# A change to a kernel

A Trainium2 kernel in Tile. Each change is traced through the code before it is run; then its result is given, and at the end why.

## The inputs

From the reference program:

~~~python
D_MODEL = 2048
BATCH = 1
SEQ = 256
DEPTH = 2
N_A_LAYERS = DEPTH // 2
N_B_LAYERS = DEPTH - N_A_LAYERS
CONV_WIDTH = 31
N_HEADS = 16
HEAD_DIM = D_MODEL // N_HEADS
D_FF = -(-(8 * D_MODEL) // (3 * 256)) * 256
BRANCHES = ((128, 1), (512, 4), (2048, 16))
BLOCK = 128
RMS_EPS = 1e-6
LN_EPS = 1e-5
kernel_name = "yoco_conformer_dilated_alibi"
_drawn_inputs = setup_inputs
def setup_inputs(seed: int = 0) -> dict:
    key = jax.random.key(seed)
    ks = jax.random.split(key, 24)
    D, F, W = D_MODEL, D_FF, CONV_WIDTH
    def dense(k, shape, fan_in):
        return jax.random.normal(k, shape, jnp.float32) * (fan_in ** -0.5)
    def gain(k, shape):
        return 1.0 + 0.02 * jax.random.normal(k, shape, jnp.float32)
    def bias(k, shape):
        return 0.02 * jax.random.normal(k, shape, jnp.float32)
    return {
        "x": jax.random.normal(ks[0], (BATCH, SEQ, D), jnp.float32),
        "a_norm_g": gain(ks[1], (N_A_LAYERS, D)),
        "conv_w1": dense(ks[2], (N_A_LAYERS, D, 2 * D), D),
        "conv_b1": bias(ks[3], (N_A_LAYERS, 2 * D)),
        "conv_dw": dense(ks[4], (N_A_LAYERS, W, D), W),
        "conv_dw_b": bias(ks[5], (N_A_LAYERS, D)),
        "conv_ln_g": gain(ks[6], (N_A_LAYERS, D)),
        "conv_ln_b": bias(ks[7], (N_A_LAYERS, D)),
        "conv_w2": dense(ks[8], (N_A_LAYERS, D, D), D),
        "conv_b2": bias(ks[9], (N_A_LAYERS, D)),
        "kv_norm_g": gain(ks[10], (D,)),
        "w_k": dense(ks[11], (D, D), D),
        "w_v": dense(ks[12], (D, D), D),
        "b_norm_g": gain(ks[13], (N_B_LAYERS, D)),
        "w_q": dense(ks[14], (N_B_LAYERS, D, D), D),
        "w_o": dense(ks[15], (N_B_LAYERS, D, D), D),
        "ffn_norm_g": gain(ks[16], (DEPTH, D)),
        "ffn_w_gate": dense(ks[17], (DEPTH, D, F), D),
        "ffn_w_up": dense(ks[18], (DEPTH, D, F), D),
        "ffn_w_down": dense(ks[19], (DEPTH, F, D), F),
        "final_norm_g": gain(ks[20], (D,)),
    }
def setup_inputs(seed=0):
    import zlib
    import numpy as np
    out = dict(_drawn_inputs(seed))
    spreads = {}
    factors = {'a_norm_g': 3.868,
     'conv_b1': 3.753,
     'conv_ln_g': 3.528,
     'conv_ln_b': 4.124,
     'kv_norm_g': 7.289,
     'b_norm_g': 8.0,
     'ffn_norm_g': 3.105,
     'final_norm_g': 2.864}
    for name, (base, spread) in spreads.items():
        noise = np.random.default_rng([zlib.crc32(name.encode()), seed]).standard_normal(out[name].shape)
        drawn = base * np.exp(spread * noise) if base else spread * noise
        out[name] = __import__('jax').numpy.asarray(drawn.astype(out[name].dtype))
    for name, factor in factors.items():
        out[name] = (out[name] * factor).astype(out[name].dtype)
    return out
~~~

## The kernel

This version passes the check below. Lines that stand in the diff are not repeated here, as marked.

~~~python
# ... lines 1 to 4 stand in the diff
from concourse import mybir
from concourse._compat import with_exitstack
F32 = mybir.dt.float32
F32R = mybir.dt.float32r
AF = mybir.ActivationFunctionType
ALU = mybir.AluOpType
AX = mybir.AxisListType
PSUM = bass.MemoryType.PSUM
P = 128
D = 2048
S = 256
DT = D // P
F = 5632
FT = F // P
NH = 16
TAPS = 31
PAD = TAPS - 1
RMS_EPS = 1e-6
LN_EPS = 1e-5
# ... lines 24 to 39 stand in the diff
    c[:, C_ONES:C_ONES + P] = 1.0 / D
    c[:, C_ID:C_ID + P] = np.eye(P, dtype=np.float32)
    c[:, C_EPS:C_EPS + 2] = RMS_EPS, LN_EPS
    p = np.arange(P)[:, None]
    k = np.arange(P)[None, :]
    for i, (qo, ko) in enumerate(((0, 0), (P, 0), (P, P))):
        dist = (p + qo) - (k + ko)
        cnt = np.zeros((P, P), np.float32)
        for window, dil in BRANCHES:
            cnt += (dist >= 0) & (dist % dil == 0) & (dist <= window)
        c[:, C_DIST + i * P:C_DIST + (i + 1) * P] = np.where(cnt > 0, dist, 1e30)
        c[:, C_CNT + i * P:C_CNT + (i + 1) * P] = cnt
    return c
def _bc(ap, n):
    return ap.unsqueeze(1).broadcast_to([ap.shape[0], n, ap.shape[1]])
@with_exitstack
def trunk(ctx: ExitStack, tc: tile.TileContext, xT, vec, const, w1, w2, wk, wv, wq, wo, wg0, wu0, wd0, wg1, wu1, wd1, out):
    nc = tc.nc
    cp = ctx.enter_context(tc.tile_pool(name="cp", bufs=1))
# ... lines 59 to 69 stand in the diff
    distm = cst[:, C_DIST:C_DIST + 3 * P]
    cnt = cst[:, C_CNT:C_CNT + 3 * P]
    def v(name, i, n=1):
# ... lines 73 to 363 stand in the diff
    }
def kernel(**inputs):
    import concourse.bacc as bacc
    from concourse.bass_utils import run_bass_kernel_spmd
    arrays = _layout(**{n: np.asarray(a) for n, a in inputs.items()})
    nc = bacc.Bacc("TRN2", target_bir_lowering=False, num_devices=1)
    args = [nc.dram_tensor(n, a.shape, mybir.dt.from_np(a.dtype), kind="ExternalInput").ap() for n, a in arrays.items()]
    o = nc.dram_tensor("out", (P, DT, S), F32, kind="ExternalOutput").ap()
    with tile.TileContext(nc) as tc:
        trunk(tc, *args, o)
    r = run_bass_kernel_spmd(nc, [arrays], core_ids=[0])
    got = r.results[0]["out"]
    return np.ascontiguousarray(got.transpose(2, 1, 0)).reshape(1, S, D)
~~~

## The check

Each version is built for the chip and then run in the instruction-level simulator with its race detector on. The run must end, and the outputs must be finite and agree with the reference within bounds. A version can fail by a data race, a semaphore race, a deadlock, NaN or inf, wrong values, a read of memory that it has not written, or a refusal by the build. The simulator fills memory that was never written with NaN and refuses most reads of bytes that still belong to an earlier tile. Tile gives a tile its slot at its first write; tiles of one tag take their slots in the order in which the code first writes them, while other ready work may be reordered; a deadlock over slots is found when the kernel is built.

## Change 1, to the kernel above

~~~diff
--- before.py
+++ after.py
@@ -1,4 +1,4 @@
-from contextlib import ExitStack
+from contextlib import ExitStack, nullcontext
 import numpy as np
 import concourse.bass as bass
 import concourse.tile as tile
@@ -24,16 +24,18 @@
 SCALE = P ** -0.5
 SLOPES = [2.0 ** (-8.0 * (h + 1) / NH) for h in range(NH)]
 BRANCHES = ((128, 1), (512, 4), (2048, 16))
-GK = 2
-NB = 512
-POOL_TAPS = 4
+GK, NB = 4, 256
+GKV, NBV = 2, 512
+RAW, AHEAD = 4, 2
+NATIVE = 4
+TAPS_OF = [(6, 0)] * 14 + [(7, 0), (3, 18)]
 _VEC = {}
 _NV = 0
 for _n, _w in (("a_g", DT), ("b1", 2 * DT), ("dw", DT * TAPS), ("dw_b", DT), ("ln_g", DT), ("ln_b", DT),
                ("b2", DT), ("kv_g", DT), ("b_g", DT), ("f0_g", DT), ("f1_g", DT), ("fin_g", DT)):
     _VEC[_n] = _NV
     _NV += _w
-C_ONES, C_ID, C_DIST, C_CNT, C_EPS = 0, P, 2 * P, 5 * P, 8 * P
+C_ONES, C_EPS, C_ID, C_DIST, C_CNT = 0, P, P + 2, 2 * P + 2, 5 * P + 2
 _NC = 8 * P + 2
 def _constants():
     c = np.zeros((P, _NC), np.float32)
@@ -59,11 +61,9 @@
     rp = ctx.enter_context(tc.tile_pool(name="rp", bufs=1))
     wp = ctx.enter_context(tc.tile_pool(name="wp", bufs=1))
     sp = ctx.enter_context(tc.tile_pool(name="sp", bufs=2))
-    ps = ctx.enter_context(tc.tile_pool(name="ps", bufs=4, space=PSUM))
     cst = cp.tile([P, _NC], F32, name="cst")
     vecs = cp.tile([P, _NV], F32, name="vecs")
-    nc.scalar.dma_start(vecs, vec)
-    nc.scalar.dma_start(cst, const)
+    nc.scalar.dma_start(vecs[:, 0:3 * DT], vec[:, 0:3 * DT])
     ones = cst[:, C_ONES:C_ONES + P]
     ident = cst[:, C_ID:C_ID + P]
     rms_eps, ln_eps = cst[:, C_EPS:C_EPS + 1], cst[:, C_EPS + 1:C_EPS + 2]
@@ -73,291 +73,444 @@
         o = _VEC[name] + i
         return vecs[:, o:o + n]
     hT = rp.tile([P, DT, S], F32, name="hT")
-    def wblock(w, c, g, lo_engine):
-        raw = wp.tile([P, GK, NB], F32, name="raw", bufs=4)
-        nc.sync.dma_start(raw, w[c, g].rearrange("p (k n) -> p k n", k=GK))
-        hi = wp.tile([P, GK, NB], F32R, name="whi", bufs=3)
-        lo = wp.tile([P, GK, NB], F32R, name="wlo", bufs=3)
-        nc.scalar.copy(hi, raw)
-        lo_engine.tensor_tensor(out=lo, in0=raw, in1=hi.bitcast(F32), op=ALU.subtract)
-        return hi, lo
-    def scratch(pool, name, bufs):
-        return pool.tile([P, 2, S], F32, name=name, bufs=bufs)
-    def ps_pair(tag="pp"):
-        return ps.tile([P, 2, S], F32, name=tag, bufs=4)
-    def project(w, c, kt_n, xh, xl, lo_engine=nc.vector):
-        banks = [ps_pair(), ps_pair()]
+    def new_x(pool, name, n=DT):
+        return pool.tile([P, n, 2, S], F32R, name=name)
+    blocks = []
+    def plan(w, u, kt_n, gk=GK):
+        blocks.extend((w, u, g, gk) for g in range(kt_n // gk))
+    for u in range(DT):
+        plan(w1, u, DT)
+    for u in range(DT // 2):
+        plan(w2, u, DT)
+    for wg, wu, wd in ((wg0, wu0, wd0), (wg1, wu1, wd1)):
+        for u in range(FT // 2):
+            plan(wg, u, DT)
+            plan(wu, u, DT)
+        for u in range(DT // 2):
+            plan(wd, u, FT)
+        if wd is wd0:
+            for c in range(D // NBV):
+                plan(wv, c, DT, GKV)
+            for w in (wk, wq, wo):
+                for u in range(DT // 2):
+                    plan(w, u, DT)
+    ready = []
+    used = [0]
+    conv_pool = []
+    def emit_block():
+        i = len(ready)
+        w, u, g, gk = blocks[i]
+        shape = [P, gk, GK * NB // gk]
+        native = NATIVE if w is w1 and g == 0 else 0
+        if native:
+            raw = conv_pool[0].tile(shape, F32, name="rawn", bufs=2)
+        else:
+            raw = wp.tile(shape, F32, name="raw", bufs=RAW)
+        hi = lo = None
+        if native < gk:
+            hi = wp.tile(shape, F32R, name="whi", bufs=AHEAD + 1)
+            lo = wp.tile(shape, F32R, name="wlo", bufs=AHEAD + 1)
+        src = w[u, g].rearrange("p (k n) -> p k n", k=gk)
+        step = gk if i >= DT // GK else 1 if i == 0 else 2
+        for s in range(0, gk, step):
+            if i < DT // GK:
+                load_x(GK * g + s, step)
+            part = slice(s, s + step)
+            nc.sync.dma_start(raw[:, part, :], src[:, part, :])
+            part = slice(max(s, native), s + step)
+            if part.start < part.stop:
+                nc.scalar.copy(hi[:, part, :], raw[:, part, :])
+                eng = nc.gpsimd if (w is w1 and i >= 6) or (w is w2 and u == 0) else nc.vector
+                eng.tensor_tensor(out=lo[:, part, :], in0=raw[:, part, :], in1=hi[:, part, :].bitcast(F32), op=ALU.subtract)
+        ready.append((raw, hi, lo))
+        if i == DT // GK - 1:
+            x_loaded()
+    def next_block(w, u, g):
+        i = used[0]
+        used[0] += 1
+        assert blocks[i][:3] == (w, u, g)
+        while len(ready) < min(len(blocks), i + 1 + AHEAD):
+            emit_block()
+        return ready[i]
+    queue = []
+    def later(n, fn):
+        queue.append([n, fn])
+    def tick():
+        for e in queue:
+            e[0] -= 1
+        for e in [e for e in queue if e[0] < 0]:
+            queue.remove(e)
+            e[1]()
+    def flush():
+        while queue:
+            tick()
+    psum = []
+    def bank2():
+        return psum[-1].tile([P, 2, 2, S], F32, name="pp", bufs=2)
+    def aux(shape):
+        return psum[-1].tile(shape, F32, name="aux", bufs=4 if len(psum) > 1 else 5)
+    def project(w, u, kt_n, x, xf=None):
+        bk = psum[-1].tile([P, 2, S], F32, name="pp", bufs=3) if xf is not None else bank2()
         for g in range(kt_n // GK):
-            hi, lo = wblock(w, c, g, lo_engine)
+            raw, hi, lo = next_block(w, u, g)
             for j in range(GK):
                 kt = g * GK + j
-                for m in range(4):
-                    o = banks[m // 2][:, m % 2, :]
+                first, last = kt == 0, kt == kt_n - 1
+                for m in range(2):
                     ws = slice(m * P, (m + 1) * P)
-                    first, last = kt == 0 and m % 2 == 0, kt == kt_n - 1
-                    sk = True
-                    nc.tensor.matmul(o, hi[:, j, ws], xh(kt), start=first, stop=False, skip_group_check=sk)
-                    nc.tensor.matmul(o, hi[:, j, ws], xl(kt), start=False, stop=False, skip_group_check=sk)
-                    nc.tensor.matmul(o, lo[:, j, ws], xh(kt), start=False, stop=last, skip_group_check=sk)
-        return banks
-    def project_nat(w, c, kt_n, xh, xl):
-        banks = [ps_pair(), ps_pair()]
-        for g in range(kt_n // GK):
-            hi, lo = wblock(w, c, g, nc.vector)
-            for j in range(GK):
-                kt = g * GK + j
+                    if xf is not None:
+                        if kt < NATIVE:
+                            passes = ((raw, xf[:, j, :]),)
+                        else:
+                            passes = ((hi, x[:, kt, 0, :]), (hi, x[:, kt, 1, :]), (lo, x[:, kt, 0, :]))
+                        for i, (a, b) in enumerate(passes):
+                            nc.tensor.matmul(bk[:, m, :], a[:, j, ws], b, start=first and m == 0 and i == 0,
+                                             stop=last and i == len(passes) - 1, skip_group_check=True)
+                    else:
+                        nc.tensor.matmul(bk[:, m, :, :], hi[:, j, ws], x[:, kt, :, :], start=first, stop=False, skip_group_check=True)
+                        nc.tensor.matmul(bk[:, m, 0, :], lo[:, j, ws], x[:, kt, 0, :], start=False, stop=last, skip_group_check=True)
+            tick()
+        return bk
+    def project_nat(w, c, x):
+        bk = bank2()
+        for g in range(DT // GKV):
+            raw, hi, lo = next_block(w, c, g)
+            for j in range(GKV):
+                kt = g * GKV + j
                 for t in range(2):
-                    o = banks[t].rearrange("p a b -> p (a b)")
-                    tsl = slice(t * P, (t + 1) * P)
-                    first, last = kt == 0, kt == kt_n - 1
-                    nc.tensor.matmul(o, xh(kt)[:, tsl], hi[:, j, :], start=first, stop=False)
-                    nc.tensor.matmul(o, xh(kt)[:, tsl], lo[:, j, :], start=False, stop=False)
-                    nc.tensor.matmul(o, xl(kt)[:, tsl], hi[:, j, :], start=False, stop=last)
-        return banks
-    def split_scaled(xh, xl, src, g):
-        nc.scalar.activation(xh, src, AF.Identity, scale=g)
-        nc.vector.scalar_tensor_tensor(out=xl, in0=src, scalar=g, in1=xh.bitcast(F32), op0=ALU.mult, op1=ALU.subtract)
+                    o = bk[:, t, :, :].rearrange("p a b -> p (a b)")
+                    ts = slice(t * P, (t + 1) * P)
+                    first, last = kt == 0, kt == DT - 1
+                    nc.tensor.matmul(o, x[:, kt, 0, ts], hi[:, j, :], start=first, stop=False)
+                    nc.tensor.matmul(o, x[:, kt, 0, ts], lo[:, j, :], start=False, stop=False)
+                    nc.tensor.matmul(o, x[:, kt, 1, ts], hi[:, j, :], start=False, stop=last)
+            tick()
+        return bk
+    def collect(bk, pool, name, bufs):
+        t = pool.tile([P, 2, S], F32, name=name, bufs=bufs)
+        nc.scalar.copy(t, bk[:, :, 1, :])
+        nc.vector.tensor_tensor(out=t, in0=bk[:, :, 0, :], in1=t, op=ALU.add)
+        return t
+    def split_scaled(x, i, g):
+        nc.scalar.activation(x[:, i, 0, :], hT[:, i, :], AF.Identity, scale=g)
+        nc.vector.scalar_tensor_tensor(out=x[:, i, 1, :], in0=hT[:, i, :], scalar=g, in1=x[:, i, 0, :].bitcast(F32),
+                                       op0=ALU.mult, op1=ALU.subtract)
     class Norm:
         def __init__(self):
             self.acc = sp.tile([P, 2, S], F32, name="sqacc", bufs=2)
             self.n = 0
-        def add(self, pair):
-            if self.n == 0:
-                nc.scalar.activation(self.acc, pair, AF.Square)
+        def add(self, pair, square=nc.scalar, add=nc.gpsimd):
+            sq = sp.tile([P, 2, S], F32, name="sq") if self.n else self.acc
+            if square is nc.scalar:
+                nc.scalar.activation(sq, pair, AF.Square)
             else:
-                sq = scratch(sp, "sq", 2)
-                nc.scalar.activation(sq, pair, AF.Square)
-                nc.gpsimd.tensor_tensor(out=self.acc, in0=self.acc, in1=sq, op=ALU.add)
+                square.tensor_tensor(out=sq, in0=pair, in1=pair, op=ALU.mult)
+            if self.n:
+                add.tensor_tensor(out=self.acc, in0=self.acc, in1=sq, op=ALU.add)
             self.n += 1
-        def rstd2(self):
-            st = ps_pair("aux")
+        def rstd(self):
+            st = aux([P, S])
             for i in range(2):
-                nc.tensor.matmul(st[:, 0, :], ones, self.acc[:, i, :], start=i == 0, stop=i == 1)
-            r = sp.tile([P, 2, S], F32, name="rstd")
-            for i in range(2):
-                nc.scalar.activation(r[:, i, :], st[:, 0, :], AF.Sqrt, bias=rms_eps)
+                nc.tensor.matmul(st, ones, self.acc[:, i, :], start=i == 0, stop=i == 1)
+            r = sp.tile([P, S], F32, name="rstd")
+            nc.scalar.activation(r, st, AF.Sqrt, bias=rms_eps)
             nc.vector.reciprocal(r, r)
-            return r
+            self.r = r
         def rstd_nat(self):
-            st = ps_pair("aux")
+            st = aux([P, 2])
             for t in range(2):
                 for i in range(2):
-                    nc.tensor.matmul(st[:, t, 0:1], self.acc[:, i, t * P:(t + 1) * P], ones[:, 0:1], start=i == 0, stop=i == 1)
+                    nc.tensor.matmul(st[:, t:t + 1], self.acc[:, i, t * P:(t + 1) * P], ones[:, 0:1], start=i == 0, stop=i == 1)
             r = sp.tile([P, 2], F32, name="rstdn")
-            nc.scalar.activation(r, st[:, :, 0], AF.Sqrt, bias=rms_eps)
+            nc.scalar.activation(r, st, AF.Sqrt, bias=rms_eps)
             nc.vector.reciprocal(r, r)
-            return r
-    def residual(banks, c, bias, g, xh, xl, norm):
-        for b in range(2):
-            ft = 4 * c + 2 * b
-            if bias is None:
-                nc.vector.tensor_tensor(out=hT[:, ft:ft + 2, :], in0=banks[b], in1=hT[:, ft:ft + 2, :], op=ALU.add)
-            else:
-                for i in range(2):
-                    nc.vector.scalar_tensor_tensor(out=hT[:, ft + i, :], in0=banks[b][:, i, :], scalar=v(bias, ft + i),
-                                                   in1=hT[:, ft + i, :], op0=ALU.add, op1=ALU.add)
-            norm.add(hT[:, ft:ft + 2, :])
-            if xh is not None:
-                for i in range(2):
-                    split_scaled(xh[:, ft + i, :], xl[:, ft + i, :], hT[:, ft + i, :], v(g, ft + i))
-    def new_act(pool, name, n=DT):
-        return pool.tile([P, n, S], F32R, name=name + "h"), pool.tile([P, n, S], F32R, name=name + "l")
-    def at(x):
-        return lambda kt: x[:, kt, :]
-    ah, al = new_act(rp, "a")
+            self.rn = r
+    def residual(bk, u, bias, norm):
+        h2 = hT[:, 2 * u:2 * u + 2, :]
+        if bias is None:
+            nc.vector.tensor_tensor(out=h2, in0=bk[:, :, 0, :], in1=h2, op=ALU.add)
+        else:
+            for i in range(2):
+                nc.vector.scalar_tensor_tensor(out=h2[:, i, :], in0=bk[:, i, 0, :], scalar=v(bias, 2 * u + i), in1=h2[:, i, :],
+                                               op0=ALU.add, op1=ALU.add)
+        nc.vector.tensor_tensor(out=h2, in0=bk[:, :, 1, :], in1=h2, op=ALU.add)
+        norm.add(h2)
+    def out_proj(w, kt_n, x, bias, g):
+        nx = new_x(rp, "x")
+        norm = Norm()
+        for u in range(DT // 2):
+            residual(project(w, u, kt_n, x), u, bias, norm)
+            for i in (2 * u, 2 * u + 1):
+                split_scaled(nx, i, v(g, i))
+        return nx, norm
+    x = new_x(rp, "x")
     norm = Norm()
-    for i in range(4):
-        nc.sync.dma_start(hT[:, 4 * i:4 * i + 4, :], xT[:, 4 * i:4 * i + 4, :])
-        for j in range(4):
-            split_scaled(ah[:, 4 * i + j, :], al[:, 4 * i + j, :], hT[:, 4 * i + j, :], v("a_g", 4 * i + j))
-        for j in range(2):
-            norm.add(hT[:, 4 * i + 2 * j:4 * i + 2 * j + 2, :])
     with tc.tile_pool(name="cv", bufs=1) as cv:
+        conv_psum = ExitStack()
+        psum.append(conv_psum.enter_context(tc.tile_pool(name="psc", bufs=1, space=PSUM)))
+        conv_pool.append(cv)
         up = cv.tile([P, DT, PAD + S], F32, name="up")
         nc.gpsimd.memset(up[:, :, 0:PAD], 0.0)
+        warm = cv.tile([P, 1], F32, name="warm")
+        nc.scalar.activation(warm, up[:, 0, 0:1], AF.Identity)
         cT = cv.tile([P, DT, S], F32, name="cT")
-        rstd = None
-        for u in range(8):
-            banks = project(w1, u, DT, at(ah), at(al), nc.gpsimd)
-            if rstd is None:
-                rstd = norm.rstd2()
-            tg, ta = (scratch(cv, "t", 4) for _ in range(2))
-            nc.vector.tensor_tensor(out=tg, in0=banks[0], in1=rstd, op=ALU.mult)
-            nc.vector.tensor_tensor(out=ta, in0=banks[1], in1=rstd, op=ALU.mult)
-            for i in range(2):
-                j = 2 * u + i
-                nc.scalar.activation(tg[:, i, :], tg[:, i, :], AF.Sigmoid, bias=v("b1", DT + j))
-                nc.vector.scalar_tensor_tensor(out=up[:, j, PAD:], in0=ta[:, i, :], scalar=v("b1", j), in1=tg[:, i, :],
-                                               op0=ALU.add, op1=ALU.mult)
-            accv = [ps_pair("aux")[:, 0, :] for _ in range(2)]
-            accp = [cv.tile([P, S], F32, name="accp", bufs=4) for _ in range(2)]
-            for i in range(2):
-                j = 2 * u + i
-                nc.scalar.activation(accv[i], up[:, j, 0:S], AF.Identity, bias=v("dw_b", j), scale=v("dw", j * TAPS))
-            for k in range(1, TAPS):
-                for i in range(2):
-                    j = 2 * u + i
-                    win, wk_ = up[:, j, k:k + S], v("dw", j * TAPS + k)
-                    if k > TAPS - 1 - POOL_TAPS:
-                        dst = accp[i] if k == TAPS - POOL_TAPS else cv.tile([P, S], F32, name="prod", bufs=4)
-                        nc.scalar.activation(dst, win, AF.Identity, scale=wk_)
-                        if k > TAPS - POOL_TAPS:
-                            nc.gpsimd.tensor_tensor(out=accp[i], in0=accp[i], in1=dst, op=ALU.add)
+        xf = cv.tile([P, NATIVE, S], F32, name="xf")
+        def load_x(kt, n):
+            nc.sync.dma_start(hT[:, kt:kt + n, :], xT[:, kt:kt + n, :])
+            for j in range(kt, kt + n):
+                if j < NATIVE:
+                    nc.vector.tensor_scalar(out=xf[:, j, :], in0=hT[:, j, :], scalar1=v("a_g", j), scalar2=None, op0=ALU.mult)
+                else:
+                    split_scaled(x, j, v("a_g", j))
+        def x_loaded():
+            nc.sync.dma_start(cst, const)
+            nc.sync.dma_start(vecs[:, 3 * DT:], vec[:, 3 * DT:])
+            for j in range(0, DT, 2):
+                norm.add(hT[:, j:j + 2, :], *((nc.gpsimd, nc.gpsimd) if j < DT // 2 else (nc.scalar, nc.vector)))
+        shift = None
+        def glu(bk, j):
+            nc.vector.tensor_tensor(out=bk, in0=bk, in1=_bc(norm.r, 2), op=ALU.mult)
+            gate = cv.tile([P, S], F32, name="gate", bufs=2)
+            nc.scalar.activation(gate, bk[:, 0, :], AF.Sigmoid, bias=v("b1", DT + j))
+            nc.vector.scalar_tensor_tensor(out=up[:, j, PAD:], in0=bk[:, 1, :], scalar=v("b1", j), in1=gate, op0=ALU.add, op1=ALU.mult)
+        diag = cv.tile([P, 2 * DT * S // P, P], F32, name="diag", tag="z")
+        first_diag = {}
+        for j in range(DT):
+            first_diag[j] = sum(n for _, n in TAPS_OF[:j])
+        def set_diag(j):
+            for k in range(TAPS_OF[j][1]):
+                nc.scalar.activation(diag[:, first_diag[j] + k, :], ident, AF.Copy, scale=v("dw", j * TAPS + k))
+        def conv(j):
+            n_pool, n_pe = TAPS_OF[j]
+            n_vec = TAPS - n_pool - n_pe
+            acc = [aux([P, S]) for _ in range(3 if n_pe else 2)]
+            parts = []
+            leaves = 0
+            def tap(k):
+                return up[:, j, k:k + S], v("dw", j * TAPS + k)
+            def on_pe():
+                for k in range(n_pe):
+                    nc.tensor.matmul(acc[2], diag[:, first_diag[j] + k, :], tap(k)[0], start=k == 0, stop=k == n_pe - 1)
+            def on_vector(k, i):
+                win, w = tap(k)
+                if i < 2:
+                    nc.scalar.activation(acc[i], win, AF.Copy, scale=w)
+                else:
+                    nc.vector.scalar_tensor_tensor(out=acc[i % 2], in0=win, scalar=w, in1=acc[i % 2], op0=ALU.mult, op1=ALU.add)
+            def products(lo, hi):
+                for k in range(lo, hi):
+                    if k % 4 == 0:
+                        parts.append(cv.tile([P, 4, S], F32, name="prod", bufs=3))
+                    dst = parts[-1][:, k % 4, :]
+                    if k == n_pool:
+                        nc.scalar.activation(dst, shift, AF.Copy, scale=-1.0)
                     else:
-                        nc.vector.scalar_tensor_tensor(out=accv[i], in0=win, scalar=wk_, in1=accv[i], op0=ALU.mult, op1=ALU.add)
-            for i in range(2):
-                nc.vector.tensor_tensor(out=cT[:, 2 * u + i, :], in0=accv[i], in1=accp[i], op=ALU.add)
-        st = ps_pair("aux")
+                        win, w = tap(TAPS - n_pool + k)
+                        if k == 0:
+                            nc.scalar.activation(dst, win, AF.Identity, scale=w, bias=v("dw_b", j))
+                        else:
+                            nc.scalar.activation(dst, win, AF.Copy, scale=w)
+            def step(n):
+                if n == 0:
+                    nonlocal leaves
+                    leaves = n_pool + (shift is not None)
+                if n == 0 and n_pe:
+                    on_pe()
+                if n < 2:
+                    products(*((0, 4) if n == 0 else (4, leaves)))
+                for i in range(n_vec):
+                    if i * 4 // n_vec == n:
+                        on_vector(n_pe + i, i)
+                a = parts[0]
+                if n == 2:
+                    for q in range(4, leaves, 4):
+                        m = min(4, leaves - q)
+                        nc.gpsimd.tensor_tensor(out=a[:, 0:m, :], in0=a[:, 0:m, :], in1=parts[q // 4][:, 0:m, :], op=ALU.add)
+                    for m in (2, 1):
+                        nc.gpsimd.tensor_tensor(out=a[:, 0:m, :], in0=a[:, 0:m, :], in1=a[:, m:2 * m, :], op=ALU.add)
+                if n == 3:
+                    for i, b in enumerate(acc):
+                        nc.vector.tensor_tensor(out=cT[:, j, :], in0=b, in1=cT[:, j, :] if i else a[:, 0, :], op=ALU.add)
+            return step
+        def set_shift():
+            nonlocal shift
+            st = aux([P, S])
+            nc.tensor.matmul(st, ones, cT[:, 0, :], start=True, stop=True)
+            shift = cv.tile([P, S], F32, name="shift")
+            nc.scalar.activation(shift, st, AF.Copy, scale=float(DT))
+        st = aux([P, 2, S])
+        left = []
+        sqa = []
+        def stats(j):
+            if j in (0, DT - 3, DT - 2, DT - 1):
+                sq = cv.tile([P, S], F32, name=f"sq{j}", bufs=1)
+                nc.scalar.activation(sq, cT[:, j, :], AF.Square)
+                if j == 0:
+                    sqa.append(sq)
+            else:
+                sq = cv.tile([P, S], F32, name="sq", bufs=2)
+                nc.scalar.activation(sq, cT[:, j, :], AF.Square)
+                nc.gpsimd.tensor_tensor(out=sqa[0], in0=sqa[0], in1=sq, op=ALU.add)
+            nc.tensor.matmul(st[:, 0, :], ones, cT[:, j, :], start=j == 0, stop=j == DT - 1, skip_group_check=True)
+            if j == DT - 3:
+                nc.tensor.matmul(st[:, 1, :], ones, sqa[0], start=False, stop=False, skip_group_check=True)
+            if j >= DT - 3:
+                nc.tensor.matmul(st[:, 1, :], ones, sq, start=False, stop=j == DT - 1, skip_group_check=True)
         for j in range(DT):
-            nc.tensor.matmul(st[:, 0, :], ones, cT[:, j, :], start=j == 0, stop=j == DT - 1)
-        mu = scratch(cv, "mu", 1)
-        for i in range(2):
-            nc.vector.tensor_copy(mu[:, i, :], st[:, 0, :])
-        st = ps_pair("aux")
-        for j in range(0, DT, 2):
-            nc.vector.tensor_tensor(out=cT[:, j:j + 2, :], in0=cT[:, j:j + 2, :], in1=mu, op=ALU.subtract)
-            sq = scratch(sp, "sq", 2)
-            nc.scalar.activation(sq, cT[:, j:j + 2, :], AF.Square)
-            for i in range(2):
-                nc.tensor.matmul(st[:, 0, :], ones, sq[:, i, :], start=j + i == 0, stop=j + i == DT - 1)
-        rl = sp.tile([P, 2, S], F32, name="rstd")
-        for i in range(2):
-            nc.scalar.activation(rl[:, i, :], st[:, 0, :], AF.Sqrt, bias=ln_eps)
-        nc.vector.reciprocal(rl, rl)
-        zh, zl = new_act(cv, "z")
-        for j in range(0, DT, 2):
-            nc.vector.tensor_tensor(out=cT[:, j:j + 2, :], in0=cT[:, j:j + 2, :], in1=rl, op=ALU.mult)
-            z = scratch(cv, "t", 4)
-            for i in range(2):
-                nc.scalar.activation(z[:, i, :], cT[:, j + i, :], AF.Silu, bias=v("ln_b", j + i), scale=v("ln_g", j + i))
-            nc.scalar.copy(zh[:, j:j + 2, :], z)
-            nc.vector.tensor_tensor(out=zl[:, j:j + 2, :], in0=z, in1=zh[:, j:j + 2, :].bitcast(F32), op=ALU.subtract)
-        ah, al = new_act(rp, "a")
-        norm = Norm()
-        for c in range(4):
-            banks = project(w2, c, DT, at(zh), at(zl))
-            residual(banks, c, "b2", "f0_g", ah, al, norm)
-    def ffn(wg, wu, wd, ah, al, norm, g):
-        with tc.tile_pool(name="ff", bufs=1) as ff:
-            hh, hl = new_act(ff, "h", FT)
-            rstd = None
-            for c in range(FT // 4):
-                pg = project(wg, c, DT, at(ah), at(al))
-                if rstd is None:
-                    rstd = norm.rstd2()
-                gate = []
-                for b in range(2):
-                    t = scratch(ff, "t", 5)
-                    nc.vector.tensor_tensor(out=t, in0=pg[b], in1=rstd, op=ALU.mult)
-                    nc.scalar.activation(t, t, AF.Silu)
-                    nc.gpsimd.tensor_tensor(out=t, in0=t, in1=rstd, op=ALU.mult)
-                    gate.append(t)
-                pu = project(wu, c, DT, at(ah), at(al))
-                for b in range(2):
-                    ft = 4 * c + 2 * b
-                    hid = gate[b]
-                    nc.vector.tensor_tensor(out=hid, in0=pu[b], in1=gate[b], op=ALU.mult)
-                    nc.scalar.copy(hh[:, ft:ft + 2, :], hid)
-                    nc.gpsimd.tensor_tensor(out=hl[:, ft:ft + 2, :], in0=hid, in1=hh[:, ft:ft + 2, :].bitcast(F32), op=ALU.subtract)
-            nh, nl = new_act(rp, "a") if g else (None, None)
-            nn = Norm()
-            for c in range(4):
-                banks = project(wd, c, FT, at(hh), at(hl))
-                residual(banks, c, None, g, nh, nl, nn)
-        return nh, nl, nn
-    ah, al, norm = ffn(wg0, wu0, wd0, ah, al, norm, "kv_g")
+            bk = project(w1, j, DT, x, xf)
+            if j == 0:
+                norm.rstd()
+                later(6, set_shift)
+                later(8, lambda: nc.gpsimd.tensor_tensor(out=cT[:, 0:2, :], in0=cT[:, 0:2, :], in1=_bc(shift, 2), op=ALU.subtract))
+            with tc.high_priority():
+                glu(bk, j)
+            step = conv(j)
+            for n in range(4):
+                later(n, lambda step=step, n=n: step(n))
+            if j + 2 < DT and TAPS_OF[j + 2][1]:
+                later(1, lambda j=j: set_diag(j + 2))
+            if j < DT - 3:
+                later(12, lambda j=j: stats(j))
+            else:
+                left.append(j)
+        flush()
+        for j in left:
+            stats(j)
+        z = cv.tile([P, DT, 2, S], F32R, name="z", tag="z")
+        with tc.manual_schedule(engines={mybir.EngineType.Activation, mybir.EngineType.DVE, mybir.EngineType.Pool}):
+            mu = cv.tile([P, S], F32, name="mu")
+            nc.scalar.copy(mu, st[:, 0, :])
+            rl = sp.tile([P, S], F32, name="rstd")
+            nc.vector.tensor_tensor(out=rl, in0=mu, in1=mu, op=ALU.mult)
+            nc.vector.tensor_tensor(out=rl, in0=st[:, 1, :], in1=rl, op=ALU.subtract)
+            nc.scalar.activation(rl, rl, AF.Sqrt, bias=ln_eps)
+            groups = [(0, 1), (1, 1)] + [(j, 2) for j in range(2, DT, 2)]
+            for j, n in groups:
+                c2 = cT[:, j:j + n, :]
+                (nc.vector if j < 2 else nc.gpsimd).tensor_tensor(out=c2, in0=c2, in1=_bc(mu, n), op=ALU.subtract)
+            nc.vector.reciprocal(rl, rl)
+            def scaled(j, n):
+                c2 = cT[:, j:j + n, :]
+                nc.vector.tensor_tensor(out=c2, in0=c2, in1=_bc(rl, n), op=ALU.mult)
+            scaled(*groups[0])
+            for i, (j, n) in enumerate(groups):
+                if i + 1 < len(groups):
+                    scaled(*groups[i + 1])
+                c2 = cT[:, j:j + n, :]
+                for q in range(n):
+                    nc.scalar.activation(c2[:, q, :], c2[:, q, :], AF.Silu, bias=v("ln_b", j + q), scale=v("ln_g", j + q))
+                (nc.scalar.copy if n == 1 else nc.vector.tensor_copy)(z[:, j:j + n, 0, :], c2)
+                nc.vector.tensor_tensor(out=z[:, j:j + n, 1, :], in0=c2, in1=z[:, j:j + n, 0, :].bitcast(F32), op=ALU.subtract)
+        conv_psum.close()
+        psum.append(ctx.enter_context(tc.tile_pool(name="ps", bufs=1, space=PSUM)))
+        x, norm = out_proj(w2, DT, z, "b2", "f0_g")
+    def ffn_hidden(ff, wg, wu, x, norm):
+        hid = new_x(ff, "hid", FT)
+        for u in range(FT // 2):
+            if u == 0:
+                later(1, norm.rstd)
+            bg = project(wg, u, DT, x)
+            t = collect(bg, ff, "t", 4)
+            nc.gpsimd.tensor_tensor(out=t, in0=t, in1=_bc(norm.r, 2), op=ALU.mult)
+            nc.scalar.activation(t, t, AF.Silu)
+            nc.gpsimd.tensor_tensor(out=t, in0=t, in1=_bc(norm.r, 2), op=ALU.mult)
+            o = collect(project(wu, u, DT, x), ff, "t", 4)
+            nc.vector.tensor_tensor(out=o, in0=o, in1=t, op=ALU.mult)
+            nc.scalar.copy(hid[:, 2 * u:2 * u + 2, 0, :], o)
+            nc.gpsimd.tensor_tensor(out=hid[:, 2 * u:2 * u + 2, 1, :], in0=o, in1=hid[:, 2 * u:2 * u + 2, 0, :].bitcast(F32),
+                                    op=ALU.subtract)
+        return hid
+    with tc.tile_pool(name="ff", bufs=1) as ff:
+        x, norm = out_proj(wd0, FT, ffn_hidden(ff, wg0, wu0, x, norm), None, "kv_g")
     with tc.tile_pool(name="at", bufs=1) as ap:
         vn = ap.tile([P, 2, D], F32, name="vn")
         kT = ap.tile([P, DT, S], F32, name="kT")
-        oh, ol = new_act(ap, "o")
-        for c in range(4):
-            banks = project_nat(wv, c, DT, at(ah), at(al))
-            if c == 0:
-                rn, rstd = norm.rstd_nat(), norm.rstd2()
-            for t in range(2):
-                nc.scalar.activation(vn[:, t, c * NB:(c + 1) * NB], banks[t].rearrange("p a b -> p (a b)"), AF.Identity,
-                                     scale=rn[:, t:t + 1])
-        for c in range(4):
-            banks = project(wk, c, DT, at(ah), at(al))
-            for b in range(2):
-                i = 4 * c + 2 * b
-                nc.vector.tensor_tensor(out=kT[:, i:i + 2, :], in0=banks[b], in1=rstd, op=ALU.mult)
-        for j in range(DT):
-            split_scaled(ah[:, j, :], al[:, j, :], hT[:, j, :], v("b_g", j))
-        for c in range(4):
-            qT = ap.tile([P, 4, S], F32, name="qT", bufs=2)
-            banks = project(wq, c, DT, at(ah), at(al))
-            for b in range(2):
-                nc.vector.tensor_tensor(out=qT[:, 2 * b:2 * b + 2, :], in0=banks[b], in1=rstd, op=ALU.mult)
-            for i in range(4):
-                h = 4 * c + i
-                sc = ps.tile([P, 3, P], F32, name="aux", bufs=4)
-                nc.tensor.matmul(sc[:, 0, :], qT[:, i, 0:P], kT[:, h, 0:P], start=True, stop=True)
-                nc.tensor.matmul(sc[:, 1:3, :], qT[:, i, P:S], kT[:, h, :], start=True, stop=True)
-                lg = ap.tile([P, 3, P], F32, name="lg", bufs=3)
-                nc.vector.scalar_tensor_tensor(out=lg.rearrange("p a b -> p (a b)"), in0=distm, scalar=-SLOPES[h] / SCALE,
-                                               in1=sc.rearrange("p a b -> p (a b)"), op0=ALU.mult, op1=ALU.add)
+        o = new_x(ap, "o")
+        def head(h, q):
+            e = ap.tile([P, 3 * P], F32, name="e", bufs=3)
+            den = sp.tile([P, 2], F32, name="den", bufs=3)
+            pT = ap.tile([P, 3, P], F32, name="pT", bufs=2)
+            halves = ((0, slice(0, P)), (1, slice(P, 3 * P)))
+            def weights():
+                sc = aux([P, 3 * P])
+                nc.tensor.matmul(sc[:, 0:P], q[:, 0:P], kT[:, h, 0:P], start=True, stop=True)
+                nc.tensor.matmul(sc[:, P:3 * P], q[:, P:S], kT[:, h, :], start=True, stop=True)
+                nc.vector.scalar_tensor_tensor(out=e, in0=distm, scalar=-SLOPES[h] / SCALE, in1=sc, op0=ALU.mult, op1=ALU.add)
                 m = sp.tile([P, 2], F32, name="m")
-                nc.vector.tensor_reduce(out=m[:, 0:1], in_=lg[:, 0, :], axis=AX.X, op=ALU.max)
-                nc.vector.tensor_reduce(out=m[:, 1:2], in_=lg[:, 1:3, :], axis=AX.XY, op=ALU.max)
-                nm = sp.tile([P, 2], F32, name="nm")
-                nc.vector.tensor_scalar(out=nm, in0=m, scalar1=-SCALE, scalar2=None, op0=ALU.mult)
-                e = ap.tile([P, 3, P], F32, name="e", bufs=3)
-                nc.scalar.activation(e[:, 0, :], lg[:, 0, :], AF.Exp, bias=nm[:, 0:1], scale=SCALE)
-                nc.scalar.activation(e[:, 1:3, :], lg[:, 1:3, :], AF.Exp, bias=nm[:, 1:2], scale=SCALE)
-                den = sp.tile([P, 2], F32, name="den")
-                ec = ap.tile([P, 3 * P], F32, name="ec", bufs=3)
-                for t, sl in ((0, slice(0, P)), (1, slice(P, 3 * P))):
-                    nc.vector.scalar_tensor_tensor(out=ec[:, sl], in0=e.rearrange("p a b -> p (a b)")[:, sl], scalar=1.0,
-                                                   in1=cnt[:, sl], op0=ALU.mult, op1=ALU.mult, accum_out=den[:, t:t + 1])
-                rd = sp.tile([P, 2], F32, name="rd")
-                nc.vector.reciprocal(rd, den)
-                pn = ap.tile([P, 3 * P], F32, name="pn", bufs=3)
-                for t, sl in ((0, slice(0, P)), (1, slice(P, 3 * P))):
-                    nc.scalar.activation(pn[:, sl], ec[:, sl], AF.Identity, scale=rd[:, t:t + 1])
-                pt = ps.tile([P, 3, P], F32, name="aux", bufs=4)
+                for t, sl in halves:
+                    nc.vector.tensor_reduce(out=m[:, t:t + 1], in_=e[:, sl], axis=AX.X, op=ALU.max)
+                nc.vector.tensor_scalar(out=m, in0=m, scalar1=-SCALE, scalar2=None, op0=ALU.mult)
+                for t, sl in halves:
+                    nc.scalar.activation(e[:, sl], e[:, sl], AF.Exp, bias=m[:, t:t + 1], scale=SCALE)
+                for t, sl in halves:
+                    nc.vector.scalar_tensor_tensor(out=e[:, sl], in0=e[:, sl], scalar=1.0, in1=cnt[:, sl], op0=ALU.mult,
+                                                   op1=ALU.mult, accum_out=den[:, t:t + 1])
+                nc.vector.reciprocal(den, den)
+                for t, sl in halves:
+                    nc.scalar.activation(e[:, sl], e[:, sl], AF.Identity, scale=den[:, t:t + 1])
+            def transpose():
+                pt = aux([P, 3, P])
                 for a in range(3):
-                    nc.tensor.transpose(pt[:, a, :], pn[:, a * P:(a + 1) * P], ident)
-                pT = ap.tile([P, 3, P], F32, name="pT", bufs=3)
+                    nc.tensor.transpose(pt[:, a, :], e[:, a * P:(a + 1) * P], ident)
                 nc.scalar.copy(pT, pt)
-                po = ps.tile([P, S], F32, name="aux", bufs=4)
+            def values():
+                po = aux([P, S])
                 nc.tensor.matmul(po, vn[:, 0, h * P:(h + 1) * P], pT[:, 0:2, :], start=True, stop=False)
                 nc.tensor.matmul(po[:, P:S], vn[:, 1, h * P:(h + 1) * P], pT[:, 2, :], start=False, stop=True)
-                nc.scalar.copy(oh[:, h, :], po)
-                nc.vector.tensor_tensor(out=ol[:, h, :], in0=po, in1=oh[:, h, :].bitcast(F32), op=ALU.subtract)
-        ah, al = new_act(rp, "a")
+                nc.scalar.copy(o[:, h, 0, :], po)
+                nc.vector.tensor_tensor(out=o[:, h, 1, :], in0=po, in1=o[:, h, 0, :].bitcast(F32), op=ALU.subtract)
+            for n, fn in zip((0, 2, 3) if h < NH - 2 else (0, 1, 2), (weights, transpose, values)):
+                later(n, fn)
+        later(1, norm.rstd)
+        later(1, norm.rstd_nat)
+        for c in range(D // NBV):
+            bk = project_nat(wv, c, x)
+            for t in range(2):
+                nc.scalar.activation(vn[:, t, c * NBV:(c + 1) * NBV], bk[:, t, :, :].rearrange("p a b -> p (a b)"), AF.Identity,
+                                     scale=norm.rn[:, t:t + 1])
+        for u in range(DT // 2):
+            if u == DT // 2 - 1:
+                for j in range(DT):
+                    later(j // GK, lambda j=j: split_scaled(x, j, v("b_g", j)))
+            t = collect(project(wk, u, DT, x), ap, "t", 3)
+            nc.gpsimd.tensor_tensor(out=kT[:, 2 * u:2 * u + 2, :], in0=t, in1=_bc(norm.r, 2), op=ALU.mult)
+        for u in range(DT // 2):
+            qT = collect(project(wq, u, DT, x), ap, "t", 3)
+            nc.vector.tensor_tensor(out=qT, in0=qT, in1=_bc(norm.r, 2), op=ALU.mult)
+            for i in range(2):
+                head(2 * u + i, qT[:, i, :])
+        x, norm = out_proj(wo, DT, o, None, "f1_g")
+    with tc.tile_pool(name="ff", bufs=1) as ff:
+        hid = ffn_hidden(ff, wg1, wu1, x, norm)
+        ot = new_x(rp, "x").bitcast(F32).rearrange("p t a s -> p (t a) s")[:, 0:DT, :]
         norm = Norm()
-        for c in range(4):
-            banks = project(wo, c, DT, at(oh), at(ol))
-            residual(banks, c, None, "f1_g", ah, al, norm)
-    _, _, norm = ffn(wg1, wu1, wd1, ah, al, norm, None)
-    rstd = norm.rstd2()
-    with tc.tile_pool(name="fo", bufs=1) as fo:
-        ot = fo.tile([P, DT, S], F32, name="ot")
-        for q in range(4):
-            for j in range(4):
-                ft = 4 * q + j
-                nc.vector.scalar_tensor_tensor(out=ot[:, ft, :], in0=hT[:, ft, :], scalar=v("fin_g", ft), in1=rstd[:, 0, :],
-                                               op0=ALU.mult, op1=ALU.mult)
-            nc.sync.dma_start(out[:, 4 * q:4 * q + 4, :], ot[:, 4 * q:4 * q + 4, :])
+        for u in range(DT // 2):
+            residual(project(wd1, u, FT, hid), u, None, norm)
+            for i in (2 * u, 2 * u + 1):
+                nc.scalar.activation(ot[:, i, :], hT[:, i, :], AF.Identity, scale=v("fin_g", i))
+        norm.rstd()
+        for q, eng in ((0, nc.vector), (3, nc.gpsimd), (1, nc.vector), (2, nc.vector)):
+            s = slice(4 * q, 4 * q + 4)
+            eng.tensor_tensor(out=ot[:, s, :], in0=ot[:, s, :], in1=_bc(norm.r, 4), op=ALU.mult)
+            (nc.scalar if q % 2 else nc.sync).dma_start(out[:, s, :], ot[:, s, :])
 def _rows(a):
     return np.ascontiguousarray(a.reshape(-1, P).T)
-def _blocks(w):
+def _blocks(w, gk=GK, nb=NB):
     k, n = w.shape
-    b = w.reshape(k // (GK * P), GK, P, n // NB, NB).transpose(3, 0, 2, 1, 4)
-    return np.ascontiguousarray(b).reshape(n // NB, k // (GK * P), P, GK * NB)
+    b = w.reshape(k // (gk * P), gk, P, n // nb, nb).transpose(3, 0, 2, 1, 4)
+    return np.ascontiguousarray(b).reshape(n // nb, k // (gk * P), P, gk * nb)
 def _layout(x, a_norm_g, conv_w1, conv_b1, conv_dw, conv_dw_b, conv_ln_g, conv_ln_b, conv_w2, conv_b2, kv_norm_g,
             w_k, w_v, b_norm_g, w_q, w_o, ffn_norm_g, ffn_w_gate, ffn_w_up, ffn_w_down, final_norm_g):
     dw = conv_dw[0].reshape(TAPS, DT, P).transpose(2, 1, 0).reshape(P, DT * TAPS)
     parts = [_rows(a_norm_g[0]), _rows(conv_b1[0]), dw, _rows(conv_dw_b[0]), _rows(conv_ln_g[0]), _rows(conv_ln_b[0]),
              _rows(conv_b2[0]), _rows(kv_norm_g), _rows(b_norm_g[0]), _rows(ffn_norm_g[0]), _rows(ffn_norm_g[1]),
              _rows(final_norm_g)]
-    w1 = conv_w1[0].reshape(D, 2, 8, NB // 2)[:, ::-1].transpose(0, 2, 1, 3).reshape(D, 2 * D)
+    w1 = conv_w1[0].reshape(D, 2, DT, P)[:, ::-1].transpose(0, 2, 1, 3).reshape(D, 2 * D)
     return {
         "xT": np.ascontiguousarray(x[0].T.reshape(DT, P, S).transpose(1, 0, 2)),
         "vec": np.ascontiguousarray(np.concatenate(parts, axis=1)),
         "const": _constants(),
-        "w1": _blocks(w1), "w2": _blocks(conv_w2[0]), "wk": _blocks(w_k), "wv": _blocks(w_v), "wq": _blocks(w_q[0]),
+        "w1": _blocks(w1), "w2": _blocks(conv_w2[0]), "wk": _blocks(w_k), "wv": _blocks(w_v, GKV, NBV), "wq": _blocks(w_q[0]),
         "wo": _blocks(w_o[0]),
         "wg0": _blocks(ffn_w_gate[0]), "wu0": _blocks(ffn_w_up[0]), "wd0": _blocks(ffn_w_down[0]),
         "wg1": _blocks(ffn_w_gate[1]), "wu1": _blocks(ffn_w_up[1]), "wd1": _blocks(ffn_w_down[1]),
~~~

### Trace

1. Hunks in order.
 - The imports gain `nullcontext`. The constants become `GK, NB = 4, 256` and `GKV, NBV = 2, 512`, with `TAPS_OF`, `NATIVE`, and the `C_*` offsets reordered.
 - `vecs` loads in pieces. One F32R tile `x` of [P,16,2,256] replaces the h/l pair.
 - A block plan with prefetch (`emit_block`, `next_block`) and a `later`/`tick` queue appear.
 - PSUM becomes `psc` (pp 3, aux 5), then `ps` (pp 2, aux 4).
 - The conv is split over taps, with `diag` sharing tag "z" with `z`. LN uses E[x²]-mu² with a shift.
 - Attention heads are deferred. The output is staged in tag "x". The host layout follows.

2. Constants. Offsets are ones 0, eps 128, id 130, dist 258, cnt 642; the end is 1026 = `_NC`. The first vec load covers columns 0:48, which are `a_g` (16) and `b1` (32). The rest and `cst` load in `x_loaded`, run when block 3 is emitted, that is in `next_block` with i=1. First users of `ones` and `dw` come after project(0). Closed.

3. PSUM banks. A conv pp tile [P,2,S] is 2 KiB, so 3+5 = 8 banks. Later a pp is 4 KiB, so 2×2+4 = 8. `aux` picks 5 while `len(psum)` is 1 and 4 after the append, and `conv_psum.close()` precedes the second pool. It fits.

4. SBUF bytes per partition.
 - Base: cst 4128, vecs 2752, hT 16384, x 32768, wp 40960, sp about 10464, sum 107456.
 - cv: up 18304, warm 32, cT 16384, xf 4096, rawn 8192, gate 2048, z 32768, prod 12288, shift 1024, four named sq 4096, sq 2048, mu 1024, sum 102304. Total 209760, against about 208 KiB.
 - ff: 90112+8192 gives 205760. The old ff peak was 96992+12608+100352 = 209952 and passed, so the new peak is below a size that already fitted.

5. Does prefetch deadlock? `next_block(i)` emits up to i+2 before block i is consumed. `whi`/`wlo` have 3 slots, held by i, i+1, i+2; i-1 has its matmuls already in the code. `rawn` has 2 slots with one native block in four, and u+1's is emitted at g=2 of u. `raw` has 4. No slot waits on a later instruction.

6. Block contents. For w1, g=0, `native` is 4, so hi/lo stay None, and project takes `raw` with `xf` for kt 0..3. Block 0 runs step=1: load_x(0..3,1) writes `xf`. Blocks 1..3 use step 2 and fill x[4..15]. x[0..3] stays unwritten, but `if kt < NATIVE` never reads it. The plan order (w1, w2, ffn0, wv, wk, wq, wo, ffn1) matches the calls; counts are 4 per u and 8 per wv column group.

7. Host w1: reshape (D,2,16,128), reversed, gives gate then value per u. `glu` uses bk[:,0] with bias DT+j and bk[:,1] with bias j. Correct.

8. Written bits in project. In conv one bank holds m=0 and m=1; only m=0, kt=0 has start. The Trainium skill's PSUM page states that the start clears the bank's bits and that a later matmul overwrites where a bit is clear, so m=1 begins clean. With `xf` None each m has its own bank: the 512-column hi matmul starts it, and lo adds on columns 0:256. The half [m,1] never sees stop, but the skill says last_mm has no effect, and `skip_group_check=True` stands.

9. Conv taps. j=0: 6 pool taps 25..30, 25 vector taps 0..24. j=14: 24..30 and 0..23. j=15: PE 0..17, vector 18..27, pool 28..30. All sum to 31. Steps fire on ticks 1..4 of the next project.

10. Shift timing, ticks counted after project(0). cT[0] is written at tick 4, `set_shift` fires at 7, cT[1] is written at 8, the subtraction from cT[0:2] at 9, stats(0) at 13. conv(1) fixes `leaves` at tick 5, when shift is None, so it holds 6. conv(2) starts at tick 9 with 7. For j=15 leaves is 4 and `products(4, 4)` is empty, so a[:,0:4] is full. Every channel loses the same per-token shift, which LN cancels.

11. Could aux slots starve? `st` is held from stats(0), each conv holds 2, j=15 holds 3; at most 1+2+2 or 1+2+3. With 5 slots the last would wait, but conv(14)'s accumulators end at step 3, before conv(15)'s first write in code. No cycle.

12. `st` as two halves. Start at j=0 clears the whole bank; half 1 is first touched at j=13 with start=False, overwriting. sqa sums j=0..12, then sq13, 14, 15 go in directly. `flush()` runs before `left`, so order holds.

13. `diag` is 64×128×4 = 32 KiB, same as z. set_diag(15) fires in project(14), 18 columns are written and 18 read. z first writes after conv(15) in code. The manual-order block holds no circular read: mu, rl, subtract, reciprocal, scaled, Silu, split.

14. Rewriting x for wq during the last wk project: j//4 = 0 fires after block 0, which read kt 0..3; group 3 fires after block 3. Each rewrite follows its reads, and Tile adds the waits.

15. Is `o` complete for project(wo,0)? Heads 14 and 15 use (0,1,2), so values fires at tick 3, after block 2 (kt 8..11). Block 3 reads kt 12..15 next. Heads 12 and 13 finish at tick 4 of the last wq project. It just holds.

16. Operands. GpSimd gets hT, cT, t, prod, raw and lo, all SBUF. Vector ops have at most one PSUM tensor (`bk`, `acc`, `st`, `sc`, `po`). `glu` writes PSUM as fp32 in place. `norm.r` and `norm.rn` are set at tick 2 of the first project that needs them. `ot` reuses tag "x" after the last wu1 read, viewed as F32, 16 of 32 rows. The code shows no definition of `manual_schedule` or `high_priority`; no fault is inferred from that.

17. Weighing. No fault was found on any printed line. The riskiest new access is the wo projection's read of o[14..15], closed by `(0, 2, 3) if h < NH - 2 else (0, 1, 2)`; next is the half-1 accumulation of `st`, closed by the start at j=0. Remaining doubt lies in builder rules for Copy with a tensor scale and in pool ordering. The forecast is that the version passes.

Verdict before the run: it passes the check (chance of passing: 87 in 100).

### Result

The version passed the check.

## Why change 1 passed

A near version read memory that it had not written, or went out of bounds:

~~~text
RuntimeError: Attempt to read data for sbuf tensor prod_484 (id: 59) accessed memory that's partially uninitialized
~~~

From that version to this one:

~~~diff
--- before.py
+++ after.py
@@ -286,4 +286,5 @@
             acc = [aux([P, S]) for _ in range(3 if n_pe else 2)]
             parts = []
+            leaves = 0
             def tap(k):
                 return up[:, j, k:k + S], v("dw", j * TAPS + k)
@@ -311,5 +312,7 @@
                             nc.scalar.activation(dst, win, AF.Copy, scale=w)
             def step(n):
-                leaves = n_pool + (shift is not None)
+                if n == 0:
+                    nonlocal leaves
+                    leaves = n_pool + (shift is not None)
                 if n == 0 and n_pe:
                     on_pe()
@@ -457,5 +460,5 @@
                 nc.scalar.copy(o[:, h, 0, :], po)
                 nc.vector.tensor_tensor(out=o[:, h, 1, :], in0=po, in1=o[:, h, 0, :].bitcast(F32), op=ALU.subtract)
-            for n, fn in ((0, weights), (2, transpose), (3, values)):
+            for n, fn in zip((0, 2, 3) if h < NH - 2 else (0, 1, 2), (weights, transpose, values)):
                 later(n, fn)
         later(1, norm.rstd)
~~~

The easiest place to break is the tick on which `shift` comes into being. `later(6, set_shift)` fires at tick 7 after `project(0)`. The four steps of `conv(1)` fire at ticks 5 to 8, and `set_shift` stands ahead of them in `queue`. So `shift` is None for steps 0 and 1 of `conv(1)` and set for step 2.

This version fixes the count under `if n == 0:`. `leaves` stays 6, `products(4, leaves)` fills two rows of `parts[1]`, and step 2 adds `min(4, 6 - 4)` = 2 rows. From `conv(2)` on, `shift` is set before step 0, so every step uses `n_pool + 1`: 7 up to `conv(13)`, 8 for `conv(14)` and 4 for `conv(15)`.

The near version evaluated `leaves = n_pool + (shift is not None)` in every step. Its step 2 got 7 and read three rows of a `prod` tile with two written, which fits "partially uninitialized" on `prod_484`. The message gives no channel; `conv(1)` is likely. The rule, from the check, is that unwritten bytes may as a rule not be read.

The near version also ran `values` of heads 14 and 15 at tick 4 of the first `wo` project, after the matmuls reading kt 12..15 were issued. The message does not show that second fault. Here `(0, 1, 2) if h >= NH - 2` in effect puts them at tick 3.

On a chip. No chip run of this version is shown, and a pass in the simulator leaves that open.

The trace in hindsight. The forecast was right. Step 10 decided it: "conv(1) fixes `leaves` at tick 5, when shift is None, so it holds 6". Step 15 closed the other line that differs, for heads 14 and 15.

Step 6 is false in "counts are 4 per u": `wd0` and `wd1` have 44 / 4 = 11 blocks per u; plan and project both use `FT`, so they still match. Step 16 is false in "set at tick 2 of the first project that needs them" for the conv, where `norm.rstd()` is called directly after `project(0)`.

The byte totals recount: 209760 and 205760. The pass settles, for the checker, step 17's doubts over Copy with a tensor scale and pool ordering, and the scheduling helpers that step 16 left undefined.

To carry over. When deferred steps share a count that depends on state set by another queued callback, list the ticks of both and check that the steps writing rows and the step reading them use the same value.
